# A change to a kernel

A Trainium2 kernel in Tile. Each change is traced through the code before it is run; then its result is given, and at the end why.

## The reference

~~~python
import numpy as np
def setup_inputs():
    B, N = 8, 2176
    return {
        "a": np.random.randn(B, N, N).astype(np.float32),
        "b": np.random.randn(B, N, N).astype(np.float32),
    }
def reference(a, b):
    prod = np.matmul(a, b)
    traces = np.diagonal(prod, axis1=1, axis2=2).sum(axis=-1)
    return traces.astype(np.float32)
import numpy as _np_drawn
_drawn = setup_inputs
def setup_inputs():
    _np_drawn.random.seed(228853995)
    return _drawn()
~~~

## The kernel

This version passes the check below.

~~~python
from contextlib import ExitStack
import concourse.bass as bass
import concourse.tile as tile
from concourse import mybir
from concourse._compat import with_exitstack
class Counted:
    def __init__(self, nc, name):
        self.sem, self.count = nc.alloc_semaphore(name), 0
    def by(self, ins, n=1):
        ins.then_inc(self.sem, n)
        self.count += n
        return self.count
@with_exitstack
def kernel_body(
    ctx: ExitStack,
    tc: tile.TileContext,
    a: bass.AP,
    b: bass.AP,
    out: bass.AP,
):
    nc = tc.nc
    P = 128
    BATCH, N, N2 = a.shape
    assert N == N2 and N % P == 0
    NT = N // P
    SIX, FIVE = 6, 5
    TWICE = 2 * SIX
    assert TWICE + FIVE == NT
    LAST = BATCH - 1
    bf16 = mybir.dt.bfloat16
    f32 = mybir.dt.float32
    MUL, ADD = mybir.AluOpType.mult, mybir.AluOpType.add
    SLOTS = 3
    HALF = 8 * P
    const = ctx.enter_context(tc.tile_pool(name="const", bufs=1))
    big = ctx.enter_context(tc.tile_pool(name="big", bufs=1))
    psum = ctx.enter_context(tc.tile_pool(name="psum", bufs=1, space=bass.MemoryType.PSUM))
    at = big.tile([P, NT, N], bf16, tag="at")
    a_six = big.tile([P, TWICE, N], bf16, tag="a_six")
    b_six = big.tile([P, TWICE, N], bf16, tag="b_six")
    five = big.tile([P, FIVE, N], bf16, tag="five")
    identity32 = const.tile([P, P], f32, tag="identity32")
    identity16 = const.tile([P, P], bf16, tag="identity16")
    ones = const.tile([P, 1], f32, tag="ones")
    sums = const.tile([P, 2 * LAST], f32, tag="sums")
    late = const.tile([P, 8], f32, tag="late")
    diagonal = const.tile([P, P], bf16, tag="diagonal")
    result = const.tile([P, BATCH], f32, tag="result")
    slots = [psum.tile([P, 8, P], f32, tag=f"aT{k}", name=f"aT{k}") for k in range(SLOTS)]
    trace_ps = psum.tile([P, P], f32, tag="trace")
    total = psum.tile([1, 2 * LAST + 1], f32, tag="total")
    groups = [(0, SIX), (SIX * P, SIX), (TWICE * P, FIVE)]
    def tiles_of(rows, start, m):
        words = rows.bitcast(f32)
        dst = at[:, :, start:start + P * m].rearrange("q v (p r) -> q v p r", r=m)
        pairs, singles = [], []
        for first, bm in groups:
            v = first // P
            if bm % 2 == 0:
                for t in range(bm // 2):
                    pairs.append((v + 2 * t, first // 2 + t, bm // 2))
            else:
                singles += [(v + r, first + r, bm) for r in range(bm)]
        for v, c0, step in pairs:
            yield (
                [(f32, r, words[:, r, c0:c0 + step * (P - 1) + 1:step]) for r in range(m)],
                dst[:, v:v + 2, :, :],
                lambda ps: ps[:, 0:m, :].bitcast(bf16).rearrange("q r (p s) -> q s p r", s=2),
            )
        each = 16 // m
        for at0 in range(0, len(singles), each):
            some = singles[at0:at0 + each]
            yield (
                [
                    (bf16, n * m + r, rows[:, r, c0:c0 + step * (P - 1) + 1:step])
                    for n, (_, c0, step) in enumerate(some) for r in range(m)
                ],
                dst[:, some[0][0]:some[0][0] + len(some), :, :],
                lambda ps, k=len(some): ps.bitcast(bf16).rearrange("q a b -> q (a b)")[
                    :, 0:k * m * P
                ].rearrange("q (n r p) -> q n p r", r=m, p=P),
            )
    six_tiles = [
        t for g in range(2)
        for t in tiles_of(a_six[:, g * SIX:(g + 1) * SIX, :], g * SIX * P, SIX)
    ]
    five_tiles = list(tiles_of(five, TWICE * P, FIVE))
    tiles = five_tiles + six_tiles
    EACH, HEAD = len(tiles), len(five_tiles)
    SECOND = HEAD + len(six_tiles) // 2
    on_vector = [n for n in range(EACH) if n % 4 == 3]
    on_scalar = [n for n in range(EACH) if n % 4 != 3]
    def flat(t):
        return t.rearrange("p r k -> p (r k)")
    def six(src):
        return src[0:TWICE * P, :].rearrange("(g p r) k -> p g (r k)", g=2, r=SIX)
    def rows_of(src, start, m, r0, r1):
        return src[start:start + P * m, :].rearrange("(p r) k -> p (r k)", r=m)[:, r0 * N:r1 * N]
    by_twos = "p (g r) k -> p g (r k)"
    def last_b(v):
        if v < TWICE:
            return b_six[:, v, :]
        return five[:, v - TWICE, :]
    class Piece:
        def __init__(self, v0, v1, lo=0, hi=N, parts=((0, P),)):
            self.v0, self.v1, self.lo, self.hi, self.parts = v0, v1, lo, hi, parts
            t, base = (b_six, 0) if v0 < TWICE else (five, TWICE)
            start, m = next((s, m) for s, m in groups if s <= v0 * P < s + m * P)
            r0, r1 = v0 - start // P, v1 - start // P
            assert r1 <= m and (v1 - v0 == 1 or (lo, hi) == (0, N))
            self.dst = flat(t[:, v0 - base:v1 - base, :])[:, lo:hi + (v1 - v0 - 1) * N]
            src = b[LAST, start:start + P * m, :].rearrange("(p r) k -> p (r k)", r=m)
            self.src = src[:, r0 * N + lo:(r1 - 1) * N + hi]
    pieces = [
        Piece(0, 6), Piece(6, 10), Piece(10, 12), Piece(12, 14), Piece(14, 15, parts=((0, 8), (8, 120), (120, P))),
        Piece(15, 16),
        Piece(16, 17, 6 * P, N), Piece(16, 17, 2 * P, 6 * P), Piece(16, 17, 0, 2 * P),
    ]
    shares = [
        (0, N, 0), (0, N, 0), (0, 0, 7), (0, 0, 6), (0, N, 0), (HALF, N, 2),
        (6 * P, 11 * P, 0), (0, 0, 0), (0, 0, 0),
    ]
    words, middle = flat(b_six[:, 0:2, :].bitcast(f32)), N // 2
    nc.scalar.dma_start(out=words, in_=rows_of(a[0], TWICE * P, FIVE, 0, 1))
    nc.scalar.copy(out=five[:, 0, :middle], in_=words[:, :middle])
    nc.vector.tensor_copy(out=five[:, 0, middle:], in_=words[:, middle:])
    with tc.tile_critical(no_gpsimd_drain=True) as section:
        def counted(name):
            return Counted(nc, name)
        d_a6, d_a5, d_b6, d_b5 = (counted(f"load_{x}") for x in ("a6", "a5", "b6", "b5"))
        d_half = [counted(f"half{g}") for g in range(2)]
        d_late = [counted(f"late{n}") for n in range(len(pieces))]
        zeros, ready = counted("zeros"), counted("ready")
        moved, made = nc.alloc_semaphore("moved"), nc.alloc_semaphore("made")
        free = [nc.alloc_semaphore(f"free{k}") for k in range(SLOTS)]
        scalar_done, vector_done = counted("scalar_done"), counted("vector_done")
        product, early, added = counted("product"), counted("early"), counted("added")
        parts, summed, resulted = counted("parts"), counted("summed"), counted("resulted")
        stored, idle = counted("stored"), nc.alloc_semaphore("idle")
        gp = nc.gpsimd
        arrivals = []
        def fetch(count, dst, src, opens=0):
            reached = count.by(gp.dma_start(out=dst, in_=src), 16)
            if opens:
                arrivals.append((count.sem, reached, opens))
        for n in range(BATCH):
            if n == 0:
                fetch(d_a5, flat(five[:, 1:FIVE, :]), rows_of(a[0], TWICE * P, FIVE, 1, FIVE), 1)
            else:
                gp.wait_ge(product.sem, 2 * n - 1)
                fetch(d_a5, flat(five), rows_of(a[n], TWICE * P, FIVE, 0, FIVE), 1)
                gp.wait_ge(made, EACH * n)
            if n < LAST:
                fetch(d_a6, a_six.rearrange(by_twos, g=2), six(a[n]), 2)
            else:
                for g in range(2):
                    fetch(
                        d_half[g], flat(a_six[:, g * SIX:(g + 1) * SIX, :]),
                        rows_of(a[n], g * SIX * P, SIX, 0, SIX), 1,
                    )
            if n == 0:
                tc.wait_critical_data_deps()
                gp.wait_ge(zeros.sem, 2)
                for t in (identity32, identity16):
                    ready.by(gp.affine_select(
                        out=t, in_=t, compare_op=mybir.AluOpType.not_equal, fill=1.0, base=0,
                        pattern=[[-1, P]], channel_multiplier=1,
                    ))
            if n < LAST:
                gp.wait_ge(made, EACH * n + HEAD)
                fetch(d_b5, flat(five), rows_of(b[n], TWICE * P, FIVE, 0, FIVE))
                if n:
                    gp.wait_ge(product.sem, 2 * n)
                fetch(d_b6, b_six.rearrange(by_twos, g=2), six(b[n]))
                continue
            gp.wait_ge(product.sem, 2 * n)
            for k, piece in enumerate(pieces):
                if piece.v0 == TWICE:
                    gp.wait_ge(made, EACH * n + HEAD)
                for p0, p1 in piece.parts:
                    fetch(d_late[k], piece.dst[p0:p1], piece.src[p0:p1])
        for _ in range(20):
            gp.sem_inc(idle)
        gp.drain()
        sp = nc.sync
        for sem, reached, opens in arrivals:
            sp.wait_ge(sem, reached)
            sp.sem_inc(moved, opens)
        pe = nc.tensor
        pe.wait_ge(ready.sem, 3)
        for k in range(SLOTS):
            pe.sem_inc(free[k])
        with pe.Fori(0, BATCH):
            for n, (moves, _, _) in enumerate(tiles):
                if n in (0, HEAD, SECOND):
                    pe.wait_ge(moved, 1).then_inc(moved, -1)
                ps = slots[n % SLOTS]
                pe.wait_ge(free[n % SLOTS], 1).then_inc(free[n % SLOTS], -1)
                for dtype, place, src in moves:
                    if dtype == f32:
                        last = pe.transpose(ps[:, place, :], src, identity32)
                    else:
                        ps16 = ps.bitcast(bf16).rearrange("q a b -> q (a b)")
                        last = pe.transpose(ps16[:, place * P:(place + 1) * P], src, identity16)
                last.then_inc(made, 1)
        pe.wait_ge(product.sem, 2 * LAST)
        early.by(pe.matmul(total[:, 0:2 * LAST], ones, sums, start=True, stop=True))
        pe.wait_ge(scalar_done.sem, BATCH)
        pe.wait_ge(vector_done.sem, BATCH)
        work = []
        for k, (piece, (lo, hi, more)) in enumerate(zip(pieces, shares)):
            mine = []
            for v in range(piece.v0, piece.v1):
                row = last_b(v)
                for c in range(piece.lo, piece.hi, P):
                    if not lo <= c < hi:
                        mine.append((k, at[:, v, c:c + P], row[:, c:c + P]))
            work += mine
            if more:
                x = at[:, piece.v1 - 1, :]
                work += [(k, x[:, 0:P], x[:, 0:4 * P])] * more
        waited, real = -1, [w for w in work if w[2].shape[-1] == P]
        for w in work:
            k, x, y = w
            if k != waited:
                pe.wait_ge(d_late[k].sem, d_late[k].count)
                waited = k
            if y.shape[-1] == P:
                ins = pe.matmul(trace_ps, x, y, start=w is real[0], stop=w is real[-1])
            else:
                pe.matmul(slots[0][:, 0:4, :], x, y, start=True, stop=True)
        added.by(ins)
        act = nc.scalar
        for n in range(BATCH):
            for t in on_scalar:
                _, dst, view = tiles[t]
                if t == on_scalar[0] and n:
                    act.wait_ge(product.sem, 2 * n)
                act.wait_ge(made, EACH * n + t + 1)
                ins = act.copy(out=dst, in_=view(slots[t % SLOTS]))
                if t != on_scalar[-1]:
                    ins.then_inc(free[t % SLOTS], 1)
                else:
                    scalar_done.by(ins)
        dve = nc.vector
        ready.by(dve.memset(ones, 1.0))
        for t in (identity32, identity16):
            zeros.by(dve.memset(t, 0.0))
        def multiply_reduce(x, y, acc, out=None):
            return dve.tensor_tensor_reduce(
                out=x if out is None else out, in0=x, in1=y, scale=1.0, scalar=0.0,
                op0=MUL, op1=ADD, accum_out=acc,
            )
        for n in range(BATCH):
            for t in on_vector:
                _, dst, view = tiles[t]
                if t == on_vector[0] and n:
                    dve.wait_ge(product.sem, 2 * n)
                dve.wait_ge(made, EACH * n + t + 1)
                ins = dve.tensor_copy(out=dst, in_=view(slots[t % SLOTS]))
                if t != on_vector[-1]:
                    ins.then_inc(free[t % SLOTS], 1)
                else:
                    vector_done.by(ins)
            dve.wait_ge(vector_done.sem, n + 1).then_inc(free[on_vector[-1] % SLOTS], 1)
            dve.wait_ge(scalar_done.sem, n + 1).then_inc(free[on_scalar[-1] % SLOTS], 1)
            if n == LAST:
                continue
            for k, (load, t, v0) in enumerate(((d_b5, five, TWICE), (d_b6, b_six, 0))):
                dve.wait_ge(load.sem, 16 * (n + 1))
                product.by(multiply_reduce(
                    flat(at[:, v0:v0 + t.shape[1], :]), flat(t), sums[:, 2 * n + k:2 * n + k + 1],
                ))
        dve.wait_ge(early.sem, 1)
        dve.reduce_sum(
            out=result[:1, 0:LAST],
            in_=total[:, 0:2 * LAST].rearrange("o (b n) -> o b n", n=2),
            axis=mybir.AxisListType.X,
        )
        cols = 0
        for k, (piece, (lo, hi, _)) in enumerate(zip(pieces, shares)):
            if hi > lo:
                dve.wait_ge(d_late[k].sem, d_late[k].count)
                t, base = (b_six, 0) if piece.v0 < TWICE else (five, TWICE)
                if piece.v1 - piece.v0 > 1:
                    x = flat(at[:, piece.v0:piece.v1, :])
                    y = flat(t[:, piece.v0 - base:piece.v1 - base, :])
                else:
                    x, y = at[:, piece.v0, lo:hi], last_b(piece.v0)[:, lo:hi]
                parts.by(multiply_reduce(x, y, late[:, cols:cols + 1]))
                cols += 1
        dve.wait_ge(added.sem, 1)
        parts.by(multiply_reduce(identity32, trace_ps, late[:, cols:cols + 1], out=diagonal))
        cols += 1
        for c in range(cols):
            pe.wait_ge(parts.sem, c + 1)
            ins = pe.matmul(
                total[:, 2 * LAST:], ones, late[:, c:c + 1], start=c == 0, stop=c == cols - 1,
            )
        summed.by(ins)
        dve.wait_ge(summed.sem, 1)
        resulted.by(dve.tensor_copy(out=result[:1, LAST:], in_=total[:, 2 * LAST:]))
        sp.wait_ge(resulted.sem, 1)
        stored.by(sp.dma_start(
            out=out.rearrange("(a b) -> a b", a=1), in_=result[:1, :],
        ), 16)
    landed = gp.to_reg(16)
    awaited = gp.wait_ge(stored.sem, landed).then_inc(stored.sem, 1)
    tc.add_manual_dep(
        awaited.ins, section.name,
        mybir.DependencyInfo(mybir.DependencyClass.NoSync, mybir.DependencyReason.DATA),
    )
_INS = ['a', 'b']
_OUTS = [((8,), 'float32')]
def kernel(**inputs):
    import numpy as _np
    import concourse.bacc as _bacc
    import concourse.tile as _tile
    from concourse import mybir as _mybir
    from concourse.bass_utils import run_bass_kernel_spmd as _run
    nc = _bacc.Bacc("TRN2", target_bir_lowering=False, num_devices=1)
    arrays, args = {}, []
    for name in _INS:
        a = _np.ascontiguousarray(inputs[name])
        if a.dtype.kind in "iu":
            a = a.astype(_np.int64)
        arrays[f"in_{name}_dram"] = a
        args.append(nc.dram_tensor(f"in_{name}_dram", a.shape, _mybir.dt.from_np(a.dtype), kind="ExternalInput").ap())
    for i, (shape, dtype) in enumerate(_OUTS):
        dt = _mybir.dt.from_np(_np.dtype(dtype))
        args.append(nc.dram_tensor(f"out_{i}_dram", shape, dt, kind="ExternalOutput").ap())
    with _tile.TileContext(nc) as tc:
        kernel_body(tc, *args)
    r = _run(nc, [arrays], core_ids=[0])
    got = tuple(r.results[0][f"out_{i}_dram"] for i in range(len(_OUTS)))
    return got[0]
~~~

## The check

Each version is built for the chip and then run in the instruction-level simulator with its race detector on. The run must end, and the outputs must be finite and agree with the reference within bounds. A version can fail by a data race, a semaphore race, a deadlock, NaN or inf, wrong values, a read of memory that it has not written, or a refusal by the build. The simulator fills memory that was never written with NaN and refuses most reads of bytes that still belong to an earlier tile. Tile gives a tile its slot at its first write; tiles of one tag take their slots in the order in which the code first writes them, while other ready work may be reordered; a deadlock over slots is found when the kernel is built.

## Change 1, to the kernel above

~~~diff
--- before.py
+++ after.py
@@ -37,10 +37,11 @@
     psum = ctx.enter_context(tc.tile_pool(name="psum", bufs=1, space=bass.MemoryType.PSUM))
     at = big.tile([P, NT, N], bf16, tag="at")
     a_six = big.tile([P, TWICE, N], bf16, tag="a_six")
-    b_six = big.tile([P, TWICE, N], bf16, tag="b_six")
-    five = big.tile([P, FIVE, N], bf16, tag="five")
+    rows = big.tile([P, NT, N], bf16, tag="rows")
+    b_six, five = rows[:, 0:TWICE, :], rows[:, TWICE:NT, :]
     identity32 = const.tile([P, P], f32, tag="identity32")
     identity16 = const.tile([P, P], bf16, tag="identity16")
+    nil = const.tile([P, P], bf16, tag="nil")
     ones = const.tile([P, 1], f32, tag="ones")
     sums = const.tile([P, 2 * LAST], f32, tag="sums")
     late = const.tile([P, 8], f32, tag="late")
@@ -50,8 +51,8 @@
     trace_ps = psum.tile([P, P], f32, tag="trace")
     total = psum.tile([1, 2 * LAST + 1], f32, tag="total")
     groups = [(0, SIX), (SIX * P, SIX), (TWICE * P, FIVE)]
-    def tiles_of(rows, start, m):
-        words = rows.bitcast(f32)
+    def tiles_of(group, start, m):
+        words = group.bitcast(f32)
         dst = at[:, :, start:start + P * m].rearrange("q v (p r) -> q v p r", r=m)
         pairs, singles = [], []
         for first, bm in groups:
@@ -72,7 +73,7 @@
             some = singles[at0:at0 + each]
             yield (
                 [
-                    (bf16, n * m + r, rows[:, r, c0:c0 + step * (P - 1) + 1:step])
+                    (bf16, n * m + r, group[:, r, c0:c0 + step * (P - 1) + 1:step])
                     for n, (_, c0, step) in enumerate(some) for r in range(m)
                 ],
                 dst[:, some[0][0]:some[0][0] + len(some), :, :],
@@ -98,17 +99,14 @@
         return src[start:start + P * m, :].rearrange("(p r) k -> p (r k)", r=m)[:, r0 * N:r1 * N]
     by_twos = "p (g r) k -> p g (r k)"
     def last_b(v):
-        if v < TWICE:
-            return b_six[:, v, :]
-        return five[:, v - TWICE, :]
+        return rows[:, v, :]
     class Piece:
         def __init__(self, v0, v1, lo=0, hi=N, parts=((0, P),)):
             self.v0, self.v1, self.lo, self.hi, self.parts = v0, v1, lo, hi, parts
-            t, base = (b_six, 0) if v0 < TWICE else (five, TWICE)
             start, m = next((s, m) for s, m in groups if s <= v0 * P < s + m * P)
             r0, r1 = v0 - start // P, v1 - start // P
             assert r1 <= m and (v1 - v0 == 1 or (lo, hi) == (0, N))
-            self.dst = flat(t[:, v0 - base:v1 - base, :])[:, lo:hi + (v1 - v0 - 1) * N]
+            self.dst = flat(rows[:, v0:v1, :])[:, lo:hi + (v1 - v0 - 1) * N]
             src = b[LAST, start:start + P * m, :].rearrange("(p r) k -> p (r k)", r=m)
             self.src = src[:, r0 * N + lo:(r1 - 1) * N + hi]
     pieces = [
@@ -117,9 +115,10 @@
         Piece(16, 17, 6 * P, N), Piece(16, 17, 2 * P, 6 * P), Piece(16, 17, 0, 2 * P),
     ]
     shares = [
-        (0, N, 0), (0, N, 0), (0, 0, 7), (0, 0, 6), (0, N, 0), (HALF, N, 2),
+        (0, N, 0), (0, N, 0), (0, 0, 0), (0, 0, 0), (0, N, 0), (HALF, N, 2),
         (6 * P, 11 * P, 0), (0, 0, 0), (0, 0, 0),
     ]
+    LOOPED, TURN = (2, 3), 4
     words, middle = flat(b_six[:, 0:2, :].bitcast(f32)), N // 2
     nc.scalar.dma_start(out=words, in_=rows_of(a[0], TWICE * P, FIVE, 0, 1))
     nc.scalar.copy(out=five[:, 0, :middle], in_=words[:, :middle])
@@ -136,6 +135,7 @@
         scalar_done, vector_done = counted("scalar_done"), counted("vector_done")
         product, early, added = counted("product"), counted("early"), counted("added")
         parts, summed, resulted = counted("parts"), counted("summed"), counted("resulted")
+        word = nc.alloc_semaphore("word")
         stored, idle = counted("stored"), nc.alloc_semaphore("idle")
         gp = nc.gpsimd
         arrivals = []
@@ -186,8 +186,15 @@
         for sem, reached, opens in arrivals:
             sp.wait_ge(sem, reached)
             sp.sem_inc(moved, opens)
+        blocks = 0
+        for k in LOOPED:
+            turns = blocks // TURN
+            blocks += (pieces[k].v1 - pieces[k].v0) * NT
+            sp.wait_ge(d_late[k].sem, d_late[k].count)
+            sp.sem_inc(word, blocks // TURN - turns)
+        assert blocks % TURN == 0
         pe = nc.tensor
-        pe.wait_ge(ready.sem, 3)
+        pe.wait_ge(ready.sem, 4)
         for k in range(SLOTS):
             pe.sem_inc(free[k])
         with pe.Fori(0, BATCH):
@@ -207,26 +214,39 @@
         early.by(pe.matmul(total[:, 0:2 * LAST], ones, sums, start=True, stop=True))
         pe.wait_ge(scalar_done.sem, BATCH)
         pe.wait_ge(vector_done.sem, BATCH)
+        y0, x0 = (t[:, pieces[LOOPED[0]].v0:pieces[LOOPED[-1]].v1, :] for t in (rows, at))
+        y0, x0 = (
+            flat(t).rearrange("p (t u c) -> p t u c", u=TURN, c=P) for t in (y0, x0)
+        )
+        pe.matmul(trace_ps, identity16, nil, start=True, stop=False)
+        with pe.Fori(0, blocks // TURN) as turn:
+            pe.wait_ge(word, 1).then_inc(word, -1)
+            for u in range(TURN):
+                pe.matmul(
+                    trace_ps, x0[:, turn, u, :], y0[:, turn, u, :],
+                    start=False, stop=False,
+                )
+            pe.matmul(slots[0][:, 0:4, :], at[:, 0, 0:P], at[:, 0, 0:4 * P], start=True, stop=True)
         work = []
         for k, (piece, (lo, hi, more)) in enumerate(zip(pieces, shares)):
-            mine = []
+            if k in LOOPED:
+                continue
             for v in range(piece.v0, piece.v1):
                 row = last_b(v)
                 for c in range(piece.lo, piece.hi, P):
                     if not lo <= c < hi:
-                        mine.append((k, at[:, v, c:c + P], row[:, c:c + P]))
-            work += mine
+                        work.append((k, at[:, v, c:c + P], row[:, c:c + P]))
             if more:
                 x = at[:, piece.v1 - 1, :]
                 work += [(k, x[:, 0:P], x[:, 0:4 * P])] * more
-        waited, real = -1, [w for w in work if w[2].shape[-1] == P]
+        waited, last = -1, [w for w in work if w[2].shape[-1] == P][-1]
         for w in work:
             k, x, y = w
             if k != waited:
                 pe.wait_ge(d_late[k].sem, d_late[k].count)
                 waited = k
             if y.shape[-1] == P:
-                ins = pe.matmul(trace_ps, x, y, start=w is real[0], stop=w is real[-1])
+                ins = pe.matmul(trace_ps, x, y, start=False, stop=w is last)
             else:
                 pe.matmul(slots[0][:, 0:4, :], x, y, start=True, stop=True)
         added.by(ins)
@@ -244,6 +264,7 @@
                     scalar_done.by(ins)
         dve = nc.vector
         ready.by(dve.memset(ones, 1.0))
+        ready.by(dve.memset(nil, 0.0))
         for t in (identity32, identity16):
             zeros.by(dve.memset(t, 0.0))
         def multiply_reduce(x, y, acc, out=None):
@@ -281,10 +302,8 @@
         for k, (piece, (lo, hi, _)) in enumerate(zip(pieces, shares)):
             if hi > lo:
                 dve.wait_ge(d_late[k].sem, d_late[k].count)
-                t, base = (b_six, 0) if piece.v0 < TWICE else (five, TWICE)
                 if piece.v1 - piece.v0 > 1:
-                    x = flat(at[:, piece.v0:piece.v1, :])
-                    y = flat(t[:, piece.v0 - base:piece.v1 - base, :])
+                    x, y = (flat(t[:, piece.v0:piece.v1, :]) for t in (at, rows))
                 else:
                     x, y = at[:, piece.v0, lo:hi], last_b(piece.v0)[:, lo:hi]
                 parts.by(multiply_reduce(x, y, late[:, cols:cols + 1]))
~~~

### Trace

1. The hunks in order.
- Pools: `b_six` and `five` become views of one tile `rows` [128, 17, 2176] bf16. A tile `nil` [128, 128] bf16 is added.
- `tiles_of`: its parameter is renamed to `group`.
- `last_b` and `Piece.dst` index `rows`.
- `shares`: entries 2 and 3 lose their 7 and 6 extra matmuls. `LOOPED, TURN = (2, 3), 4` appears.
- A semaphore `word` is added. SP waits for `d_late[2]` and `d_late[3]` and raises `word`. The PE start count becomes 4.
- PE: a zero matmul into `trace_ps`, then a `Fori` with four accumulating matmuls and one extra matmul into `slots[0]`. The later work omits pieces 2 and 3 and never uses `start=True`.
- DVE: a memset of `nil`. The final products take their views from `at` and `rows`.

2. Do the merged views fit and keep their bytes? The old tiles took 12*2176*2 = 52224 and 5*2176*2 = 21760 bytes per partition, and `rows` takes 73984, the same sum. `nil` adds 256. `five` starts at element 12*2176, which is even, so its fp32 view is aligned. `five[:, 0]` is written by the two copies before the section, and `five[:, 1:5]` by the first fetch. These are disjoint bytes, as before. The copies read `b_six[:, 0:2]`, and the first overwrite of that comes after `tc.wait_critical_data_deps()` on GpSimd. This part holds.

3. Is `ready` counted correctly? The increments are `memset(ones)`, `memset(nil)` and two `affine_select`, four in all, and PE waits for 4. The wait can be met only by all of them, so `nil` and `identity16` are written before PE reads them.

4. How many turns, and is `word` enough? Piece 2 covers v 10 to 12: 2*17 = 34 blocks, and 34 // 4 = 8. Piece 3 brings the total to 68, and 17 - 8 = 9. The loop makes 68 // 4 = 17 turns. Turns 0 to 7 use blocks 0 to 31, all in piece 2. Turn 8 uses blocks 32 to 35, with 34 and 35 from piece 3. Its decrement is the ninth, so it needs the second `sem_inc(word, 9)`, made after `d_late[3]` reaches 16. Turn 16 uses blocks 64 to 67 and leaves `word` at 0. All increments come from SP in order, so there is no starvation and no early start.

5. Can SP be stuck ahead of this? Its earlier waits are for A arrivals, the last being `d_half[1]`. Pieces 2 and 3 are fetched by GpSimd after `product` reaches 14, and need nothing from the new loop. No cycle forms.

6. Are the loop operands in range? `rows[:, 10:14, :]` flattens to 4*2176 = 8704 elements, which is 17*4*128. Both views match, and each block is [128, 128] bf16 in SBUF. The output is fp32 in PSUM. Whether the builder takes `turn` directly as an index is not decided by a printed line; the Trainium skill does not say.

7. Does the accumulation start cleanly? The `nil` matmul has `start=True` and writes zeros over all 128 columns of `trace_ps`, setting its bits. The PSUM page of the Trainium skill states that a first matmul clears one whole bank in the quadrants it writes. `slots[0][:, 0:4, :]` is 4*128*4 = 2048 bytes, one bank of another tile, so the extra matmul in each turn does not clear the sum. Later work adds with `start=False`. Blocks of pieces 5 to 8 remain in `work`, and the last real one closes the group and is last in the list.

8. Is the extra matmul's output free? PE has waited for `scalar_done` at 8 and `vector_done` at 8, so both engines have finished with the slots. No later reader of `slots[0]` exists.

9. Are its inputs quiet? The new line is `pe.matmul(slots[0][:, 0:4, :], at[:, 0, 0:P], at[:, 0, 0:4 * P], ...)`. It reads `at[:, 0, 0:512]` in each of 17 turns. Who else touches `at[:, 0]` at that stage? The DVE walk starts with `Piece(0, 6)` and share `(0, N, 0)`, so `hi > lo`. It takes `x = flat(at[:, 0:6, :])` and calls `multiply_reduce(x, y, late[:, 0:1])` without `out`. In that function `out=x if out is None else out`, so the instruction writes its products over `at[:, 0:6, :]`. The bytes `at[:, 0, 0:512]` lie inside.

10. Does anything order that DVE write with the PE reads? Before the write DVE waits for `early` at 1, which PE raises before the loop, and for `d_late[0]`. Nothing from the loop is awaited. On the other side PE waits for `scalar_done`, `vector_done`, and in the loop `word`. `word` follows SP's waits for `d_late[2]` and `d_late[3]`, which are DMA completions. GpSimd issues the pieces without waiting for `parts`. PE's first wait for `parts` is in the final `for c in range(cols)` loop, after all of these matmuls. The DVE wait for `added` comes after the write to `at[:, 0:6]`. Thus neither order is fixed: a read after `vector_done` and a write after `d_late[0]` are concurrent.

11. Was the old dummy read different? It used `x = at[:, piece.v1 - 1, :]`, giving v 11 and 13, which DVE does not write. For piece 5 it read `at[:, 15, 0:512]`, while DVE writes columns 1024 to 2175. Those remain disjoint. The new constant 0 moves the read into a row that DVE overwrites in place.

12. Do the real loop reads suffer likewise? They read `at[:, 10:14]` and `rows[:, 10:14]`. DVE's in-place pieces are v 0 to 6, 6 to 10, 14, half of 15 and columns 768 to 1407 of 16. All are disjoint. The useful sum therefore stays right, as the racing matmul's result is discarded.

13. Weighing: sums, counts, banks and space hold. The accepted index form of `turn` is a small doubt. The unordered DVE write and PE read of `at[:, 0, 0:512]` exist on every schedule, whatever the timing, and a race detector that goes by ordering should report them. The output itself would probably be right, but the forecast is failure by a data race.

Verdict before the run: it fails with a data race (chance of passing: 6 in 100).

### Result

The version failed with a data race.

~~~text
RaceCondition: Single-core race (core 0)
READ(at_64) without proper synchronization with prior op WRITE(at_64) which is DVE instruction #83, but this READ is only synchronized with DVE instructions through #81.
Prior Instruction I-975 : DVE TENSOR_TENSOR_REDUCE wait:S[late0]>=16 out=[dt.bfloat16@at_64_set:[[36992, 128], [1, 13056]], dt.float32@late_72_set:[[8, 128], [1, 1]]] in=[dt.bfloat16@at_64_set:[[36992, 128], [1, 13056]], dt.bfloat16@rows_66_set:[[36992, 128], [1, 13056]], 0, 1] isa_opcode=174 verify=True op_name=TENSOR_TENSOR_REDUCE rd1_en=True subdim=0 shape=CustomDveShape.TTSS imm2=0.0 row=1 perf_max=0 stateful=False 
Current Instruction I-465 :  PE Matmult out=[dt.float32@aT0_75_set:[[1024, 128], [1, 512]]] in=[dt.bfloat16@at_64_set:[[36992, 128], [1, 512]], dt.bfloat16@at_64_set:[[36992, 128], [1, 128]]] start_tensor_calc=True stop_tensor_calc=True tile_size=(128, 128) tile_position=(0, 0) 
~~~

## Trying a fix

Steps 9 and 10 found it. The prior write is I-975, DVE instruction #83: 13056 = 6 * 2176 elements of `at`, after `late0`. The current read is PE's I-465, 512 and 128 elements into `aT0`; PE is synchronized with DVE only through #81.

~~~diff
--- before.py
+++ after.py
@@ -227,5 +227,6 @@
                     start=False, stop=False,
                 )
-            pe.matmul(slots[0][:, 0:4, :], at[:, 0, 0:P], at[:, 0, 0:4 * P], start=True, stop=True)
+            x = at[:, pieces[LOOPED[-1]].v1 - 1, :]
+            pe.matmul(slots[0][:, 0:4, :], x[:, 0:P], x[:, 0:4 * P], start=True, stop=True)
         work = []
         for k, (piece, (lo, hi, more)) in enumerate(zip(pieces, shares)):
~~~

`pieces[3].v1 - 1` is 13, and `shares[3]` gives DVE nothing there, so no in-place product writes those bytes; the waits for `scalar_done` and `vector_done` cover their earlier writes. No count, semaphore or space total changes. What remains is a fault hidden behind the first one, in the reads indexed by `turn` or in `word`. Recounting `word` gives 8 + 9 = 17 for 17 turns, so a pass is likely. Chance of passing: 88 in 100.

The patched version passed the check.

The run confirms that reading row 13 of `at` clears the race and that no second fault was hidden; the patched version was not run on a chip. The patch cures the fault for the check by moving the read to bytes that no late DVE product writes. It adds no wait and gives up no overlap or part of the change. Rows 10 to 12, also in the looped pieces, would serve as well.

## Why change 1 failed

The deciding rule is that engines run in parallel and are ordered only through semaphores, as the Trainium skill's page "Trainium Architecture — The Big Picture" states. A read and a write of the same bytes on two engines therefore need an order made by waits, either directly or through a chain of them. Before the change no such wait was needed: the filler matmuls read only bytes outside the late DVE products.

By the code, a chip's output would be unharmed: the matmul fills `slots[0]`, which nobody reads afterwards, and a PE read cannot disturb the DVE product. A chip was not run.

On a chip. Only the checker objects to this; by the code and the pages no harm to the result on a chip follows (not run).

The trace in hindsight. The forecast of a data race was right, and steps 9 and 10 decided it. Step 1 is false in one detail: it says that the later work never uses `start=True`, but the two filler matmuls of piece 5 in that work still write `slots[0][:, 0:4, :]` with `start=True, stop=True`; only the matmuls into `trace_ps` there all use `start=False`. The forecast does not rest on it. The counts stand: 34 blocks in each looped piece, 8 and 9 increments of `word`, 17 turns. Step 6 left open whether the builder takes `turn` as an index; the first run reached the simulator, so the build accepted it, and the patched version keeps the form. Step 12's disjoint real operands also stand in the patched version, which passed with no second fault.

To carry over. When an instruction gets new source operands, even one whose result is discarded, check those bytes against every write by another engine or a DMA that no chain of waits orders with the read, including outputs that default to an input.
